# A change to a kernel

A Trainium2 kernel in Tile. Each change is traced through the code before it is run; then its result is given, and at the end why.

## The inputs

From the reference program:

~~~python
D_MODEL = 1024
BATCH = 1
SEQ = 1024
DEPTH = 2
N_A = DEPTH // 2
N_B = DEPTH - N_A
N_VRES = max(N_A - 1, 0)
HEAD_DIM = 64
N_HEADS = D_MODEL // HEAD_DIM
D_FF = 4 * D_MODEL
DECAY_LORA = 64
AAA_LORA = 64
MV_LORA = 32
GATE_LORA = 160
Q_BLOCK = 128
N_MOD = 6
NORM_EPS = 1e-6
GN_EPS = 64e-5
L2_EPS = 1e-12
kernel_name = 'yoco_rwkv7_fox_hybrid'
_drawn_inputs = setup_inputs
def setup_inputs(seed: int = 0) -> dict:
    key = jax.random.key(seed)
    keys = iter(jax.random.split(key, 48))
    f32 = jnp.float32
    def nrm(shape, scale):
        return jax.random.normal(next(keys), shape, f32) * scale
    def unif(shape, lo, hi):
        return jax.random.uniform(next(keys), shape, f32, lo, hi)
    D = D_MODEL
    return {
        'x': nrm((BATCH, SEQ, D), 1.0),
        'c': nrm((BATCH, D), 1.0),
        'mod_w': nrm((DEPTH, D, N_MOD * D), 0.2 * D ** -0.5),
        'mod_b': nrm((DEPTH, N_MOD * D), 0.01),
        'norm_mix_g': 1.0 + nrm((DEPTH, D), 0.02),
        'norm_mlp_g': 1.0 + nrm((DEPTH, D), 0.02),
        'mlp_up': nrm((DEPTH, D, D_FF), D ** -0.5),
        'mlp_down': nrm((DEPTH, D_FF, D), D_FF ** -0.5),
        'rw_mu': unif((N_A, 6, D), 0.0, 1.0),
        'rw_wr': nrm((N_A, D, D), D ** -0.5),
        'rw_wk': nrm((N_A, D, D), D ** -0.5),
        'rw_wv': nrm((N_A, D, D), D ** -0.5),
        'rw_wo': nrm((N_A, D, D), D ** -0.5),
        'rw_w0': unif((N_A, D), -6.0, 0.0),
        'rw_w1': nrm((N_A, D, DECAY_LORA), D ** -0.5),
        'rw_w2': nrm((N_A, DECAY_LORA, D), 0.1 * DECAY_LORA ** -0.5),
        'rw_a0': nrm((N_A, D), 0.1),
        'rw_a1': nrm((N_A, D, AAA_LORA), D ** -0.5),
        'rw_a2': nrm((N_A, AAA_LORA, D), 0.1 * AAA_LORA ** -0.5),
        'rw_g1': nrm((N_A, D, GATE_LORA), D ** -0.5),
        'rw_g2': nrm((N_A, GATE_LORA, D), GATE_LORA ** -0.5),
        'rw_kk': 0.85 + nrm((N_A, D), 0.02),
        'rw_ka': 1.0 + nrm((N_A, D), 0.02),
        'rw_rk': nrm((N_A, N_HEADS, HEAD_DIM), 0.1),
        'rw_lnw': 1.0 + nrm((N_A, D), 0.02),
        'rw_lnb': nrm((N_A, D), 0.01),
        'rw_v0': 1.0 + nrm((N_VRES, D), 0.02),
        'rw_v1': nrm((N_VRES, D, MV_LORA), D ** -0.5),
        'rw_v2': nrm((N_VRES, MV_LORA, D), 0.1 * MV_LORA ** -0.5),
        'kv_norm_g': 1.0 + nrm((D,), 0.02),
        'kv_mod_w': nrm((D, 2 * D), 0.2 * D ** -0.5),
        'kv_mod_b': nrm((2 * D,), 0.01),
        'kv_w': nrm((D, 2 * D + N_HEADS), D ** -0.5),
        'kv_fb': unif((N_HEADS,), 1.0, 5.0),
        'kv_kg': 1.0 + nrm((HEAD_DIM,), 0.02),
        'fx_wqg': nrm((N_B, D, 2 * D), D ** -0.5),
        'fx_qg': 1.0 + nrm((N_B, HEAD_DIM), 0.02),
        'fx_wo': nrm((N_B, D, D), D ** -0.5),
        'final_g': 1.0 + nrm((D,), 0.02),
    }
def setup_inputs(seed=0):
    import zlib
    import numpy as np
    out = dict(_drawn_inputs(seed))
    spreads = {}
    factors = {'norm_mix_g': 2.76,
     'rw_w1': 8.0,
     'rw_w2': 8.0,
     'rw_kk': 4.916,
     'rw_ka': 4.842,
     'rw_lnw': 5.403,
     'rw_lnb': 24.213,
     'kv_norm_g': 8.0,
     'kv_mod_b': 8.0,
     'kv_kg': 8.0,
     'fx_qg': 8.0,
     'final_g': 23.912,
     'norm_mlp_g': 3.259}
    for name, (base, spread) in spreads.items():
        noise = np.random.default_rng([zlib.crc32(name.encode()), seed]).standard_normal(out[name].shape)
        drawn = base * np.exp(spread * noise) if base else spread * noise
        out[name] = __import__('jax').numpy.asarray(drawn.astype(out[name].dtype))
    for name, factor in factors.items():
        out[name] = (out[name] * factor).astype(out[name].dtype)
    return out
~~~

## The kernel

This version passes the check below. Parts that the changes do not touch are left out, as marked.

~~~python
from contextlib import ExitStack
import concourse.bass as bass
import concourse.tile as tile
from concourse import mybir
F32 = mybir.dt.float32
F32R = mybir.dt.float32r
BF16 = mybir.dt.bfloat16
AF = mybir.ActivationFunctionType
ALU = mybir.AluOpType
AX = mybir.AxisListType
PSUM = bass.MemoryType.PSUM
T = 1024
HT = 512
D = 1024
KT = 8
NH = 16
HD = 64
# ... lines 18 to 55 left out
class K:
# ... lines 57 to 59 left out
    def tap(self, name, src):
        if name in self.dbg:
            self.nc.sync.dma_start(out=self.dbg[name], in_=src)
# ... lines 63 to 70 left out
    def bank(self):
        p, tag, n = self.banks[self.nbank % len(self.banks)]
        self.nbank += 1
        return p.tile([128, HT], F32, name=tag, tag=tag, bufs=n)
    def small(self):
        p, tag, n = self.smalls[self.nsmall % len(self.smalls)]
        self.nsmall += 1
        return p.tile([128, HT], F32, name=tag, tag=tag, bufs=n)
    def load_w(self, src, shape=(128, KT, 128)):
# ... lines 80 to 83 left out
        self.w_load = nc.sync.dma_start(out=raw, in_=src)
# ... lines 85 to 87 left out
    def mm3(self, ps, wh, wl, hs, k, first, last):
        mm = self.nc.tensor.matmul
        for p, (_, hh, hl) in zip(ps, hs):
            mm(out=p, lhsT=wh, rhs=hh[k], start=first, stop=False)
        for p, (_, hh, hl) in zip(ps, hs):
            mm(out=p, lhsT=wh, rhs=hl[k], start=False, stop=False)
        for p, (_, hh, hl) in zip(ps, hs):
            mm(out=p, lhsT=wl, rhs=hh[k], start=False, stop=last)
# ... lines 96 to 98 left out
    def beside(self, g, other, n):
        due = 0.0
        while True:
# ... lines 102 to 106 left out
            self.take(other, int(due))
            due -= int(due)
    def take(self, g, n):
        for _ in range(n):
            next(g, None)
    def proj(self, hs, src, mts, evac, lead=1):
        mts = list(mts)
        for g in [mts[:lead]] + [[m] for m in mts[lead:]]:
            w = [self.load_w(src(m)) for m in g]
            ps = [[self.bank() for _ in hs] for _ in g]
# ... lines 117 to 124 left out
    def split(self, out_h, out_l, src, eng=None):
        self.nc.scalar.copy(out=out_h, in_=src)
        (eng or self.nc.vector).tensor_tensor(out=out_l, in0=src, in1=out_h.bitcast(F32), op=ALU.subtract)
    def mod(self, src, n0, bcol, out):
        nc = self.nc
        mp, bufs, n = self.mod_pool
        for c in range(0, D, n):
            acc = mp.tile([128, n], F32, name="modacc", tag="modacc", bufs=2 if bufs > 5 else 1)
            for k in range(KT):
                w = mp.tile([128, n], F32, name="modw", tag="modw", bufs=bufs)
                self.mod_load = nc.sync.dma_start(out=w, in_=src[k * 128:(k + 1) * 128, n0 + c:n0 + c + n])
# ... lines 136 to 141 left out
            ps = self.small()
# ... lines 143 to 152 left out
    def gains(self, g, sc, out):
        self.nc.vector.scalar_tensor_tensor(out=out, in0=sc, scalar=1.0, in1=g, op0=ALU.add, op1=ALU.mult)
# ... lines 155 to 161 left out
    def rms_g(self, x, out, groups=(3, 7)):
        nc = self.nc
        ps = self.small()
# ... lines 165 to 177 left out
    def normed(self, x, rs, A, sh, hh, hl):
        nc = self.nc
        for k in range(KT):
            t = self.t()
            nc.vector.scalar_tensor_tensor(out=t, in0=x[k], scalar=A[:, k:k + 1], in1=rs, op0=ALU.mult, op1=ALU.mult)
            nc.scalar.activation(out=hh[k], in_=t, func=AF.Identity, bias=sh[:, k:k + 1])
            nc.vector.scalar_tensor_tensor(out=hl[k], in0=t, scalar=sh[:, k:k + 1], in1=hh[k].bitcast(F32), op0=ALU.add, op1=ALU.subtract)
    def pool(self, es, name, bufs=1, side="left", space=None):
        kw = dict(space=space) if space else {}
        return es.enter_context(self.tc.tile_pool(name=name, bufs=bufs, side=side, **kw))
    def run(self, stop=99):
        tc, nc, ap = self.tc, self.nc, self.ap
        V, S = nc.vector, nc.scalar
        with ExitStack() as es:
            cp = self.cp = self.pool(es, "const")
# ... lines 193 to 203 left out
            V.tensor_scalar(out=self.blk_m, in0=self.cst("blk"), scalar1=1.0 / HD, scalar2=None, op0=ALU.mult)
# ... lines 205 to 219 left out
            V.tensor_scalar(out=self.qg8, in0=self.col("qg"), scalar1=-HD ** -0.5, scalar2=None, op0=ALU.mult)
            self.md = cp.tile([128, 112], F32, name="md")
            self.A = cp.tile([128, 40], F32, name="A")
            self.G = cp.tile([128, 32], F32, name="G")
            dr = es.enter_context(tc.tile_pool(name="dram", bufs=1, space=bass.MemoryType.DRAM))
# ... lines 225 to 227 left out
            self.Vd = dt("Vd", [T, D])
# ... lines 229 to 233 left out
            self.Ld = dt("Ld", [2 * KT, 128, 8, HD])
            self.T16d = dt("T16d", [2 * KT, 2, 64, 256])
            self.gad = dt("gad", [128, T])
            self.tp = self.pool(es, "tmp", 4)
            self.wp = self.pool(es, "wring", 3)
            self.weng = nc.gpsimd
            pg = self.pool(es, "pg", space=PSUM)
            self.banks, self.nbank = [(pg, "pj", 2)], 0
            self.smalls, self.nsmall = [(pg, "pms", 1)], 0
            er = es.enter_context(ExitStack())
            zp = self.pool(er, "zp")
            self.zt = zp.tile([128, T], F32, name="zt")
            self.sv = zp.tile([128, KT, HD], F32, name="sv")
            self.pe = self.pool(er, "pe", space=PSUM)
            el = es.enter_context(ExitStack())
            rest, done, dense = self.phase_rwkv(el)
            units = self.phase_wkv(er, rest, done)
            e1 = es.enter_context(ExitStack())
            ed = es.enter_context(ExitStack())
            eg = es.enter_context(ExitStack())
            x = [None, None]
            wo = lambda m: ap["wo"][m]
            def beside():
                yield from dense
                el.close()
                self.xq = self.pool(e1, "x0", side="right")
# ... lines 260 to 262 left out
                    yield
                x[0] = self.load_x(self.xq, 0)
                hs = self.gated(0, self.hp)
                yield from self.proj([hs], wo, range(KT), self.residual(x, self.G[:, 0:8]), lead=2)
                yield from self.mlp(x, 0, (0,), self.hp, self.mid)
            m0 = beside()
            units(m0)
            xq, hp, md = self.xq, self.hp, self.mid
            er.close()
            if stop <= 2:
                return
            ex = es.enter_context(ExitStack())
# ... lines 275 to 281 stand in the diff
            hp1 = self.pool(eh, "hp1", 8)
            with ExitStack() as e2:
                self.mod_pool = self.pool(e2, "mp"), 2, D
                hs = self.gated(1, hp1)
                self.take(m0, self.ND[0])
                self.drain(self.proj([hs], wo, range(KT), self.residual(x, self.G[:, 0:8]), lead=2))
                m1 = self.mlp(x, 0, (1,), hp1, md)
                self.take(m1, 2)
                self.take(m0, self.ND[1])
                self.drain(m0)
                self.take(m1, 40)
                def mods():
                    for j in range(6):
                        yield from self.layer_mod(1, j)
                    for j in range(2):
                        yield from self.mod(ap["kvmodw"], j * D, PC["kvmodb"] + j * 8, self.md[:, 96 + j * 8:104 + j * 8])
                self.beside(mods(), m1, self.NMD)
                for o, j in ((16, 2), (24, 5)):
                    V.tensor_scalar(out=self.G[:, o:o + 8], in0=self.mdc(1, j), scalar1=1.0, scalar2=None, op0=ALU.add)
                self.gains(self.col("nmix1", 0, 8), self.mdc(1, 1), self.A[:, 16:24])
# ... lines 302 to 308 stand in the diff
                self.drain(m1)
            eg.close()
            for n in self.dbg:
                self.tap(n, getattr(self, n))
            if self.tap_x(x, stop, 3):
                ed.close()
                return
            ev = self.pool(e3, "evq", 2, side="right")
            def queries():
                yield from self.query(q0, ev)
                q1 = self.norm_half(x, 1, rs[1], self.A[:, 16:24], self.mdc(1, 0), hp)
                yield from self.query(q1, ev)
            q = queries()
            self.phase_kv(x, rs, kv, hp1, q, ev)
            eh.close()
            ex.close()
            if stop <= 4:
                return
            self.phase_fox(q, pg)
            e3.close()
            self.phase_out(x, hp, pg, es)
    def norm_half(self, x, j, rs, A, sh, hp):
        hh = [hp.tile([128, HT], F32R, name="hh", tag="hh") for k in range(KT)]
# ... lines 332 to 343 stand in the diff
    NMA = 7
    KL = 4
    RP = 0
    MK = 0
# ... lines 348 to 360 stand in the diff
        if stop == at:
            for j in range(2):
                for k in range(KT):
                    self.nc.sync.dma_start(out=self.ap["out"][k][:, j * HT:(j + 1) * HT], in_=x[j][k])
        return stop == at
    def load_x(self, pool, j):
        x = [pool.tile([128, HT], F32, name=f"x{j}{k}") for k in range(KT)]
        for k in range(KT):
            self.nc.sync.dma_start(out=x[k], in_=self.ap["xT"][k][:, j * HT:(j + 1) * HT])
        return x
    def phase_rwkv(self, es):
        tc, nc, ap = self.tc, self.nc, self.ap
        V, S, G = nc.vector, nc.scalar, nc.gpsimd
        hp1 = self.pool(es, "h1", side="right")
        ev = self.pool(es, "ev", 2, side="right")
        xj = self.pool(es, "xj", 8, side="right")
# ... lines 377 to 386 left out
        eh = ExitStack()
# ... lines 388 to 393 left out
        G.memset(self.zt[64:65], 1.0)
        with ExitStack() as ex:
            xp = self.pool(ex, "xin")
            x = [self.load_x(xp, 0), None]
            rs = [xp.tile([128, HT], F32, name=f"rs{j}") for j in range(2)]
            def norm_g(j):
                for k in range(KT):
                    if j == 0:
                        G.memset(h[0][k][:, 0:1], 0.0)
                    else:
                        G.tensor_copy(out=h[1][k][:, 0:1], in_=h[0][k][:, HT:HT + 1])
                    t = self.t()
                    V.scalar_tensor_tensor(out=t, in0=x[j][k], scalar=self.A[:, k:k + 1], in1=rs[j], op0=ALU.mult, op1=ALU.mult)
                    S.activation(out=h[j][k][:, 1:], in_=t, func=AF.Identity, bias=self.mdc(0, 0)[:, k:k + 1])
                    yield
            with ExitStack() as e2:
                self.mod_pool = self.pool(e2, "mp", side="right"), self.NMA, D
                self.rms(x[0], rs[0], range(KT))
# ... lines 412 to 414 left out
            ex.enter_context(tc.issue_after(self.mod_load.ins))
            self.drain(norm_g(0))
            self.mod_pool = self.pool(eh, "mp2", side="right"), self.NMW, D
            def second():
                x[1] = self.load_x(xp, 1)
                yield from self.rms_g(x[1], rs[1])
                yield from norm_g(1)
            k = self.stream(h, 0, 2, xj, ev, al, self.KL)
            self.take(k, self.KA)
            k = self.both(self.lora_wa(h, 0, lw, al), k, 1)
            self.take(k, self.NS0)
            def mods():
                for i in (2, 3, 4, 5):
                    yield from self.layer_mod(0, i)
                V.tensor_scalar(out=self.G[:, 0:8], in0=self.mdc(0, 2), scalar1=1.0, scalar2=None, op0=ALU.add)
                V.tensor_scalar(out=self.G[:, 8:16], in0=self.mdc(0, 5), scalar1=1.0, scalar2=None, op0=ALU.add)
                self.gains(self.col("nmlp0", 0, 8), self.mdc(0, 4), self.A[:, 8:16])
            m = mods()
            if self.MK:
                with tc.issue_after(self.w_load.ins):
                    self.take(m, 2)
            self.beside(second(), k, self.NS)
            for _ in k:
                self.take(m, self.MK)
        r = self.stream(h, 0, 1, xj, ev, al)
        if self.RP:
            with tc.high_priority():
# ... lines 442 to 448 stand in the diff
            self.take(v, self.N0)
            eh.close()
        def dense():
            yield from v
            yield from self.lora_wa(h, 1, lw, al)
            for i in (1, 2, 0):
                yield from self.stream(h, 1, i, xj, ev, al)
            yield from self.lora_g(h, 1, lw)
        def rest():
            for _ in self.both(self.lora_g(h, 0, lw), r, 3):
                self.take(m, 1)
# ... lines 460 to 462 left out
    def both(self, a, b, n):
        for _ in a:
            yield
            for _ in range(n):
                if next(b, 0) is None:
                    yield
        yield from b
    def lora_wa(self, h, j, lw, al):
        nc, S = self.nc, self.nc.scalar
        s = slice(j * HT, (j + 1) * HT)
        ps = self.bank()
# ... lines 474 to 479 left out
        S.activation(out=self.zt[0:64, s], in_=ps[0:64], func=AF.Tanh)
        S.copy(out=al[:, s], in_=ps[64:128])
    def lora_g(self, h, j, lw):
        nc, S = self.nc, self.nc.scalar
        s = slice(j * HT, (j + 1) * HT)
        ps = [self.bank() for _ in range(2)]
# ... lines 486 to 492 left out
        for a, p in ((g, ps[0]), (self.zt[96:128, s], ps[1][96:128])):
# ... lines 494 to 496 left out
    def stream(self, h, half, which, xj, ev, al, lead=2):
        nc, ap = self.nc, self.ap
        V, S, PE = nc.vector, nc.scalar, nc.tensor
        ident = self.cst("ident")
        j = half
        s = slice(j * HT, (j + 1) * HT)
        def e(n, b=2):
            return ev.tile([128, HT], F32, name=n, tag=n, bufs=b)
        def evac_v(m, j, ps):
# ... lines 506 to 508 left out
            pt = self.small()
            for i in range(4):
                PE.transpose(out=pt[:, i * 128:(i + 1) * 128], in_=v[:, i * 128:(i + 1) * 128], identity=ident)
            ptv = pt.rearrange("p (g c) -> p g c", c=HD)
            mean = ev.tile([128, 8], F32, name="vm", tag="vm")
            V.tensor_reduce(out=mean, in_=ptv, axis=AX.X, op=ALU.add)
            V.tensor_scalar(out=mean, in0=mean, scalar1=1.0 / HD, scalar2=None, op0=ALU.mult)
            vc = e("e1").rearrange("p (g c) -> p g c", c=HD)
            V.tensor_tensor(out=vc, in0=ptv, in1=mean[:, :, None].broadcast_to([128, 8, HD]), op=ALU.subtract)
            nc.sync.dma_start(
                out=self.Vd.rearrange("(a p) d -> p a d", p=128)[:, j * 4:(j + 1) * 4, m * 128:(m + 1) * 128],
# ... lines 520 to 524 left out
        st = []
        def evac_k(m, j, ps):
# ... lines 527 to 529 left out
            pn = self.small()
            PE.matmul(out=pn, lhsT=self.cst("blk"), rhs=kk, start=True, stop=True)
            V.tensor_scalar(out=kk, in0=pn, scalar1=1e-24, scalar2=None, op0=ALU.max)
            st.append((m, kr, kk))
            if len(st) < 2:
                return
            for m, kr, kk in st:
                S.activation(out=kk, in_=kk, func=AF.Ln)
            for m, kr, kk in st:
                S.activation(out=kk, in_=kk, func=AF.Exp, scale=-0.5)
            for m, kr, kk in st:
                a2, at, kp = ev.tile([64, 128], F32, name="a2", tag="a2"), e("e2", 1), e("e3", 1)
                nc.sync.dma_start(out=a2, in_=ap["a2"][m])
                pa = self.small()
                PE.matmul(out=pa, lhsT=a2, rhs=al[:, s], start=True, stop=True)
# ... lines 545 to 549 left out
                for dst, src in ((self.kkd, kk), (self.kpd, kp), (self.bd, at)):
                    nc.sync.dma_start(out=dst[m][:, s], in_=src)
            st.clear()
# ... lines 553 to 561 left out
        yield from self.proj([(j, hh, hl)], lambda m: ap[w][m], range(KT), evac, lead=lead)
    def shift(self, h):
        xx = self.t()
        self.nc.gpsimd.tensor_tensor(out=xx, in0=h[:, 0:HT], in1=h[:, 1:HT + 1], op=ALU.subtract)
        return xx
    def mix(self, h, xx, j, k):
        o = self.t()
        self.nc.vector.scalar_tensor_tensor(out=o, in0=xx, scalar=self.col("mu", j * 8 + k), in1=h[:, 1:HT + 1], op0=ALU.mult, op1=ALU.add)
        return o
    def phase_wkv(self, es, rest, done):
        tc, nc, ap = self.tc, self.nc, self.ap
        V, S, G, PE = nc.vector, nc.scalar, nc.gpsimd, nc.tensor
# ... lines 574 to 585 stand in the diff
        def erl(n, shape, bufs=2):
            return wa.tile(shape, F32, name=n, tag=n, bufs=bufs)
        def bank(n, bufs=1):
            return (self.pe if n == "pe" else pool["p"]).tile([128, 512], F32, name=n, tag=n, bufs=bufs)
        P = erl("P", [128, C, HD + 1], 1)
        V.memset(P[:, :, 0:1], 1.0)
        carry = erl("carry", [128, W], 1)
        V.memset(carry, 1.0)
        V.memset(carry[:, 0:W:HD], 0.0)
        mask = self.cst("mask")[:, None, :]
        c3 = lambda a: a.rearrange("p (c t) -> p c t", t=HD)
        def each(lhs, rhs, rows=64, r0=0, o0=0, n=64, ps=None):
            ps = ps if ps is not None else bank("pl", 2)
            for c in range(C):
                for e in range(2):
                    b, o = e * 64 + r0, e * 64 + o0
                    PE.matmul(out=ps[o:o + rows, c * n:(c + 1) * n], lhsT=lhs(b, c), rhs=rhs(b, c), start=True, stop=True)
                if c == 3 and n == 64:
                    yield
            yield
# ... lines 606 to 624 stand in the diff
            V.tensor_tensor_scan(out=Pi, data0=carry, data1=Pi, initial=0.0, op0=ALU.mult, op1=ALU.add)
            S.activation(out=P[:, :, 1:], in_=c3(Pi), func=AF.Exp, scale=-DECAY)
            S.activation(out=Pi, in_=Pi, func=AF.Exp, scale=DECAY)
            pc = erl("pc", [128, C], 3)
            G.tensor_copy(out=pc, in_=P[:, :, HD])
            V.scalar_tensor_tensor(out=bk[:, :, 0], in0=bk[:, :, 0], scalar=0.5, in1=c3(Pi), op0=ALU.mult, op1=ALU.mult)
            V.scalar_tensor_tensor(out=ar[:, 0], in0=ar[:, 0], scalar=-1.0, in1=P[:, :, 0:64], op0=ALU.mult, op1=ALU.mult)
            lb = erl("lb", [128, C, HD])
            ps = yield from each(lambda b, c: bk[b:b + 64, c, 0], lambda b, c: ar[b:b + 64, 0, c], ps=bank("pe"))
# ... lines 634 to 641 stand in the diff
            lblk = erl("lblk", [64, 16, 16], 1)
            for h in range(2):
                for b in range(4):
                    q, r = (h * 4 + b) * C, h * 64 + b * 16
                    nc.sync.dma_start(out=lblk[q:q + C], in_=self.Ld[u, r:r + 16, :, b * 16:(b + 1) * 16].rearrange("s c t -> c s t"))
            ti, tm = erl("ti", [64, 2, 16, 16], 1), erl("tm", [64, 64], 1)
            tT = ti[:, 1]
            G.memset(tT, 0.0)
            G.memset(tT.rearrange("p a b -> p (a b)")[:, 0:256:17], 1.0)
            for s in range(15):
                n = 15 - s
                t3 = tm[:, :n * (s + 1)].rearrange("p (a b) -> p a b", b=n)
                V.tensor_tensor(out=t3, in0=lblk[:, s:s + 1, s + 1:].broadcast_to([64, s + 1, n]), in1=tT[:, 0:s + 1, s:s + 1].broadcast_to([64, s + 1, n]), op=ALU.mult)
                V.tensor_tensor(out=tT[:, 0:s + 1, s + 1:], in0=tT[:, 0:s + 1, s + 1:], in1=t3, op=ALU.add)
            S.copy(out=ti[:, 0], in_=tT.rearrange("p a b -> p b a"))
            nc.sync.dma_start(out=self.T16d[u].rearrange("i q f -> q i f"), in_=ti.rearrange("p i a b -> p i (a b)"))
            w.update(ar=ar, bk=bk, lb=lb, pc=pc, kr=kr)
        def late(u, w):
            j, p, ts = where(u)
            ar, bk, lb = w["ar"], w["bk"], w["lb"]
            tt, ta = lng("tt", [128, C, HD]), lng("ta", [128, C, 32], 1)
            dn, dT = pool["d"][u % 2]
            for h in range(2):
                for b in range(4):
                    q, r = (h * 4 + b) * C, slice(h * 64 + b * 16, h * 64 + (b + 1) * 16)
# ... lines 667 to 674 stand in the diff
                for c in range(4):
                    for e in range(2):
                        PE.matmul(out=pss[e][:, c * 128:(c + 1) * 128], lhsT=bk[H[e], q * 4 + c].rearrange("p i t -> p (i t)"), rhs=ar[H[e], :, q * 4 + c], start=True, stop=True)
                    if c % 2:
                        yield
                for e in range(2):
                    V.tensor_tensor(out=sc[:, q * 4:(q + 1) * 4, e].rearrange("p c i t -> p c (i t)"), in0=pss[e].rearrange("p (c t) -> p c t", t=128),
                                    in1=mask.broadcast_to([128, 4, 128]), op=ALU.mult)
            ps = bank("pl", 2)
            for c in range(C):
                for e in range(2):
                    PE.matmul(out=ps[H[e], c * HD:(c + 1) * HD], lhsT=sc[64:128, c, e, 0], rhs=uv[64:128, c, e], start=True, stop=True)
                if c % 4 == 3:
                    yield
            xk = sc[:, :, 0, 0]
            S.copy(out=xk, in_=c3(ps))
            x1 = lng("x1", [128, C, HD], 1)
            ps = yield from each(lambda b, c: lb[b:b + 64, c], lambda b, c: dn[b:b + 64, c])
            V.tensor_tensor(out=x1, in0=ps, in1=self.cst("mask16")[:, None, :].broadcast_to([128, C, HD]), op=ALU.mult)
            ps = yield from each(lambda b, c: dT[b:b + 32, c, 0:32], lambda b, c: x1[b:b + 32, c, 0:32], rows=32, n=32)
            for e in range(2):
                r = slice(e * 64, e * 64 + 32)
# ... lines 697 to 703 stand in the diff
                S.copy(out=x2[r], in_=ps[r])
            ps = yield from each(lambda b, c: x2[b:b + 32, c], lambda b, c: tt[b:b + 32, c, 32:64], rows=32, r0=32, n=32)
            for e in range(2):
                r = slice(e * 64, e * 64 + 32)
                S.copy(out=tt[r, :, 32:64], in_=ps[r])
            bv = lng("bv", [128, W], 1)
            nc.sync.dma_start(out=two(bv), in_=pair(self.VTd, p, ts))
            ps = bank("pl", 2)
            PE.matmul(out=ps, lhsT=self.cst("blk"), rhs=w["kr"], start=True, stop=True)
            yield
            V.tensor_tensor(out=bv, in0=ps, in1=bv, op=ALU.mult)
            nc.sync.dma_start(out=pair(self.bvd, p, ts), in_=two(bv))
            bkt = lng("bkt", [128, C, 2, HD])
            for h, copy in ((0, S.copy), (4, V.tensor_copy)):
                ps = bank("pl", 2)
                for c in range(4):
                    PE.transpose(out=ps[:, c * 128:(c + 1) * 128], in_=bk[:, h + c].rearrange("p i t -> p (i t)"), identity=ident)
                yield
                copy(out=bkt[:, h:h + 4].rearrange("p c e d -> p (c e d)"), in_=ps)
            w.update(uv=uv, sc=sc, xk=xk, bkt=bkt, tt=tt)
        def chain(u, w):
# ... lines 725 to 784 stand in the diff
        self.ngated = 0
# ... lines 786 to 792 stand in the diff
            ps = self.small()
            PE.matmul(out=ps, lhsT=self.blk_m, rhs=rs, start=True, stop=True)
            yield
# ... lines 796 to 803 stand in the diff
                V.scalar_tensor_tensor(out=y[:, c], in0=y[:, c], scalar=self.col("lnw", p + q), in1=rs[:, c], op0=ALU.mult, op1=ALU.mult)
                V.scalar_tensor_tensor(out=y[:, c], in0=y[:, c], scalar=self.col("lnb", p + q), in1=bv[:, c], op0=ALU.add, op1=ALU.add)
                PE.matmul(out=ps[:, c], lhsT=g2[:, 0], rhs=ga, start=True, stop=False)
                PE.matmul(out=ps[:, c], lhsT=g2[96:128, 1], rhs=self.zt[96:128, ts], start=False, stop=True)
                yield
            V.tensor_tensor(out=y, in0=y, in1=ps, op=ALU.mult)
            nc.sync.dma_start(out=pair(self.yd, p, ts), in_=two(y))
            self.ngated += 1
        ws = [{} for _ in range(2 * KT)]
        def step(gens):
            for _ in range(self.NR):
                for g in gens:
# ... lines 816 to 819 left out
        def units(beside):
# ... lines 821 to 824 left out
            pool.update(s=self.pool(es, "wkv", 2), p=self.pool(es, "pm", space=PSUM))
            pool["d"] = [(pool["s"].tile([128, C, HD], F32, name=f"dn{i}", bufs=1), pool["s"].tile([128, C, HD], F32, name=f"dT{i}", bufs=1)) for i in range(2)]
            for pr in pool["d"]:
                for d in pr:
                    G.memset(d, 0.0)
            self.beside(late(0, ws[0]), beside, self.NP[2])
            last = iter(())
            for u in range(2 * KT):
# ... lines 833 to 840 left out
                gens = [[pg, self.PR, 0.0], [last, self.NG8 if u == 8 else self.NG, 0.0], [beside, self.NA if u < self.UA else self.NC if u < self.UC else self.NB, 0.0]]
                ch = chain(u, ws[u])
                while True:
                    with tc.high_priority():
                        ins = next(ch, None)
                    if ins is None:
                        break
                    with ExitStack() as ea:
                        for i in ins:
                            if i is not None and self.GATE:
                                ea.enter_context(tc.issue_after(i.ins))
                        step(gens)
                self.drain(pg)
                self.drain(last)
                last = gate(u, ws[u])
            self.drain(last)
# ... lines 857 to 870 left out
    def out_fox(self, x, j, hp):
# ... lines 872 to 878 left out
        yield from self.proj([(j, hh, hl)], lambda m: self.ap["fwo"][m], range(KT), self.residual(x, self.G[:, 16:24]))
    def mlp(self, x, l, js, hp, md):
        nc, ap = self.nc, self.ap
        hs = []
        for j in js:
            rs = md.tile([128, HT], F32, name="mr", tag="mr", bufs=2)
            yield from self.rms_g(x[j], rs)
            hs.append(self.norm_half(x, j, rs, self.A[:, 8 + 16 * l:16 + 16 * l], self.mdc(l, 3), hp))
        gain = self.G[:, 8 + 16 * l:16 + 16 * l]
# ... lines 888 to 896 left out
        def down(c):
            ms = [[(j, [mid[c * 2 + k, j][0] for k in range(2)], [mid[c * 2 + k, j][1] for k in range(2)]) for j in js]][0]
            evac = self.residual(x, gain)
            for q in range(2):
                wh, wl = self.load_w(ap["down"][l][c * 2 + q], (128, 2, 4, 128))
                for i in range(4):
                    ps = [self.bank() for _ in js]
# ... lines 904 to 913 left out
    def evac_norm(self, ev, dst, gain, n):
        nc = self.nc
        V, S, PE = nc.vector, nc.scalar, nc.tensor
        st = []
        def f(m, j, ps):
            sq = ev.tile([128, HT], F32, name="sq", tag="sq", bufs=3)
            S.activation(out=sq, in_=ps, func=AF.Square)
            pn = self.small()
            PE.matmul(out=pn, lhsT=self.blk_m, rhs=sq, start=True, stop=True)
            st.append((m, j, ps, pn, ev.tile([128, HT], F32, name="rn", tag="rn", bufs=3), sq))
            if len(st) < n:
                return
            for m, j, ps, pn, rn, sq in st:
                S.activation(out=rn, in_=pn, func=AF.Ln, bias=self.eps)
            for m, j, ps, pn, rn, sq in st:
                S.activation(out=rn, in_=rn, func=AF.Exp, scale=-0.5)
            for m, j, ps, pn, rn, sq in st:
# ... lines 931 to 934 left out
                for d, src in zip(dst, o):
                    nc.sync.dma_start(out=d[m][:, j * HT:(j + 1) * HT], in_=src.bitcast(F32))
            st.clear()
# ... lines 938 to 949 left out
    def phase_kv(self, x, rs, kv, hp1, q, ev):
        tc, nc, ap = self.tc, self.nc, self.ap
        V, S, PE = nc.vector, nc.scalar, nc.tensor
        ident = self.cst("ident")
        with ExitStack() as es:
            fp = self.pool(es, "fgate", 1)
            self.rms(x[1], rs[1])
            self.take(q, self.NK)
# ... lines 958 to 960 left out
            def evac(m, j, ps):
# ... lines 962 to 966 left out
                pt = self.small()
                for i in range(4):
                    PE.transpose(out=pt[:, i * 128:(i + 1) * 128], in_=v[:, i * 128:(i + 1) * 128], identity=ident)
                pt = pt.rearrange("p (a e d) -> p a e d", e=2, d=HD)
                for e2, n in ((0, "qh"), (1, "ql")):
                    o = er(n).rearrange("p (a i d) -> p a i d", i=2, d=HD)
# ... lines 973 to 975 left out
            hs = [kv, self.norm_half(x, 1, rs[1], self.A[:, 32:40], self.md[:, 96:104], hp1)]
            mts = [m for i in range(KT) for m in (i, KT + i)]
            g = self.proj(hs, lambda m: (ap["wk2"][m] if m < KT else ap["wv2"][m - KT]), mts, evac, lead=self.LK)
            self.take(g, 16 * self.LK + 8)
            wf, wfl = self.load_w(ap["wf"], (128, KT, NH))
            ps = [self.bank() for _ in range(2)]
# ... lines 982 to 991 left out
            self.take(g, 16)
            pt = self.small()
            for i in range(8):
                PE.transpose(out=pt[:, i * NH:(i + 1) * NH], in_=fx[:, i * 128:(i + 1) * 128], identity=ident[0:NH, 0:NH])
# ... lines 996 to 998 left out
            self.take(g, 8)
            pc = self.small()
            PE.matmul(out=pc[:, 0:128], lhsT=self.cst("tri"), rhs=lf2, start=True, stop=True)
            PE.matmul(out=pc[:, 128:256], lhsT=self.cst("ones"), rhs=lf2, start=True, stop=True)
            tot = fp.tile([128, 9, NH], F32, name="tot", tag="tot", bufs=1)
            V.memset(tot[:, 0], 0.0)
            V.tensor_copy(out=tot[:, 1:], in_=pc[:, 128:256].rearrange("p (a h) -> p a h", h=NH))
# ... lines 1006 to 1008 left out
            V.tensor_tensor(out=F, in0=pc[:, 0:128], in1=tot[:, 0:8].rearrange("p a h -> p (a h)"), op=ALU.add)
# ... lines 1010 to 1014 left out
            for i in range(2):
                for j in range(2):
                    self.take(g, 8)
                    fr = er("qh")
                    pt = self.small()
                    for a in range(4):
                        t = j * 4 + a
                        PE.transpose(out=pt[0:NH, a * 128:(a + 1) * 128], in_=nf[:, i, t * NH:(t + 1) * NH], identity=ident)
# ... lines 1023 to 1025 left out
    def phase_fox(self, q, pg):
        with ExitStack() as ea:
            wp = self.pool(ea, "att0", 2)
            psa = self.pool(ea, "psa", 1, space=PSUM)
            self.banks = [(pg, "pj", 2)]
            self.smalls = [(pg, "pms", 1)]
            self.take(q, self.NF0)
            self.beside(self.attend(0, wp, psa), q, self.NQ)
            self.drain(q)
    def phase_out(self, x, hp, pg, es):
        with ExitStack() as em:
            md = self.pool(em, "mid1", 3, side="right")
            def first():
                yield from self.out_fox(x, 0, hp)
                yield from self.mlp(x, 1, (0,), hp, md)
            m0 = first()
            with ExitStack() as ea:
                wp = self.pool(ea, "att1", 2)
                psa = self.pool(ea, "psa1", 1, space=PSUM)
                self.beside(self.attend(1, wp, psa), m0, self.NM)
            px = self.pool(es, "px2", space=PSUM)
            self.banks = [(pg, "pj", 2)] * 2 + [(px, "pk", 4)] * 4
            self.smalls = [(pg, "pms", 1), (px, "pmt", 1)]
            hp1 = self.pool(es, "hp1", 8)
            md1 = self.pool(es, "mid2", 6)
            self.take(m0, self.NF)
            self.drain(self.out_fox(x, 1, hp1))
            m1 = self.mlp(x, 1, (1,), hp1, md1)
            self.take(m1, 2)
            self.drain(m0)
        self.take(m1, 100)
        fin = self.pool(es, "fin", 8)
# ... lines 1058 to 1066 left out
    def attend(self, half, wp, psa):
        tc, nc = self.tc, self.nc
        V, S, G, PE = nc.vector, nc.scalar, nc.gpsimd, nc.tensor
# ... lines 1070 to 1072 left out
        hq = slice(s0, s0 + HT)
        def load(h):
            p, e = divmod(h, 2)
            rows = slice(e * 64, (e + 1) * 64)
# ... lines 1077 to 1081 left out
            G.memset(qa[64:66].bitcast(F32), 1.0)
# ... lines 1083 to 1090 left out
        def scores(ops, t, l, Ps):
# ... lines 1092 to 1094 left out
            q = slice(t * 128, (t + 1) * 128)
# ... lines 1096 to 1100 left out
            for i in range(ns):
                o = psa.tile([128, 512], F32, name="ps", tag="ps", bufs=2)
                ps.append(o)
                PE.matmul(out=o[:, 0:r], lhsT=qs[:, q], rhs=kh[:, i * n:i * n + r], start=True, stop=False)
                PE.matmul(out=o[:, 0:r], lhsT=qa[:, q], rhs=ka[:, i * n:i * n + r], start=False, stop=i < ns - 1)
                if i == ns - 1:
                    PE.matmul(out=o[:, n - 128:n], lhsT=self.identb, rhs=self.maskqk, start=False, stop=True)
# ... lines 1108 to 1111 left out
            if b == 0:
                G.memset(P[:, w:], 0.0)
# ... lines 1114 to 1119 left out
        def values(ops, j, Ps, o, e, then):
# ... lines 1121 to 1123 left out
            def products(k, th, tl):
                for i in range(2):
                    c = slice(i * 256, (i + 1) * 256)
                    PE.matmul(out=po, lhsT=va[:, k + i], rhs=th[:, c], start=k + i == 0, stop=False)
                    PE.matmul(out=po, lhsT=va[:, k + i], rhs=tl[:, c], start=False, stop=k + i == n - 1)
                if k + 2 < n:
                    return
                main, low = slice(e * 64, (e + 1) * 64), slice((1 - e) * 64, (2 - e) * 64)
                s = slice(j * 256, (j + 1) * 256)
# ... lines 1133 to 1136 left out
            for k in range(0, n, 2):
                pt = psa.tile([128, 512], F32, name="pt", tag="pt", bufs=2)
                for i in range(2):
                    for b in range(2):
                        PE.transpose(out=pt[:, i * 256 + b * 128:i * 256 + (b + 1) * 128], in_=Ps[b][:, (k + i) * 128:(k + i + 1) * 128], identity=ident)
# ... lines 1142 to 1148 left out
        def finish(h, l, o):
# ... lines 1150 to 1154 left out
            ps = self.small()
            PE.transpose(out=ps[0:4, 0:128], in_=r1, identity=ident)
# ... lines 1157 to 1164 left out
            for u in range(2):
                nc.sync.dma_start(out=rb[u * 64:(u + 1) * 64], in_=self.rd[h - 1 + u:h + u, hq].broadcast_to([64, HT]))
            G.tensor_tensor(out=rb, in0=rb, in1=g, op=ALU.mult)
            G.tensor_tensor(out=o, in0=o, in1=rb, op=ALU.mult)
# ... lines 1169 to 1171 left out
        for h in range(NH):
# ... lines 1173 to 1177 left out
            for j in range(2):
                Ps = []
                yield from scores(ops, 2 * j, l, Ps)
                if next(prev, 0) is None:
# ... lines 1182 to 1188 left out
    def phase_final(self, x, j, pool):
        nc = self.nc
        rs = self.rs[j]
# ... lines 1192 to 1195 left out
        yield from self.rms_g(x[j], rs, (3, 6, 7))
        for k in [i for p in zip(range(n), range(n, 2 * n)) for i in p] + list(range(2 * n, KT)):
            yield
            if k < n:
                t = y[k]
                nc.gpsimd.tensor_tensor(out=t, in0=t, in1=rs, op=ALU.mult)
            else:
                t = pool.tile([128, HT], F32, name="yf", tag="yf")
                nc.vector.scalar_tensor_tensor(out=t, in0=x[j][k], scalar=self.col("fing", k), in1=rs, op0=ALU.mult, op1=ALU.mult)
            nc.sync.dma_start(out=self.ap["out"][k][:, j * HT:(j + 1) * HT], in_=t)
def layout(inputs):
# ... lines 1207 to 1233 left out
    return {
# ... lines 1235 to 1240 left out
        "w2": split8(np.concatenate([g["rw_w2"][0], g["rw_w0"]], 0)),
# ... lines 1242 to 1264 left out
~~~

## The check

Each version is built for the chip and then run in the instruction-level simulator with its race detector on. The run must end, and the outputs must be finite and agree with the reference within bounds. A version can fail by a data race, a semaphore race, a deadlock, NaN or inf, wrong values, a read of memory that it has not written, or a refusal by the build. The simulator fills memory that was never written with NaN and refuses most reads of bytes that still belong to an earlier tile. Tile gives a tile its slot at its first write; tiles of one tag take their slots in the order in which the code first writes them, while other ready work may be reordered; a deadlock over slots is found when the kernel is built.

## Change 1, to the kernel above

~~~diff
--- before.py
+++ after.py
@@ -275,7 +275,8 @@
             px = self.pool(ex, "px", space=PSUM)
             self.banks = [(pg, "pj", 2)] * 2 + [(px, "pk", 4)] * 4
             self.smalls = [(pg, "pms", 1), (px, "pmt", 1)]
-            x[1] = self.load_x(self.pool(es, "x1"), 1)
+            xq1 = self.pool(es, "x1")
+            x[1] = self.load_x(xq1, 1)
             e3 = es.enter_context(ExitStack())
             hp2 = self.pool(e3, "hp2", 8)
             eh = es.enter_context(ExitStack())
@@ -302,7 +303,7 @@
                 self.gains(self.col("nmlp1", 0, 8), self.mdc(1, 4), self.A[:, 24:32])
                 self.gains(self.col("kvg", 0, 8), self.md[:, 104:112], self.A[:, 32:40])
                 self.take(m1, 100)
-                rs = self.rs = [xq.tile([128, HT], F32, name=f"rs{j}") for j in range(2)]
+                rs = self.rs = [xq1.tile([128, HT], F32, name=f"rs{j}") for j in range(2)]
                 self.rms(x[0], rs[0])
                 kv = self.norm_half(x, 0, rs[0], self.A[:, 32:40], self.md[:, 96:104], hp)
                 q0 = self.norm_half(x, 0, rs[0], self.A[:, 16:24], self.mdc(1, 0), hp2)
@@ -332,12 +333,12 @@
         hl = [hp.tile([128, HT], F32R, name="hl", tag="hl") for k in range(KT)]
         self.normed(x[j], rs, A, sh, hh, hl)
         return j, hh, hl
-    N0 = 17
+    N0 = 33
     NR = 4
     NMD = 4.5
     SG = 2
     EF = 1
-    NG8 = 0.8
+    NG8 = 1.6
     UA = 7
     UC = 10
     NMW = 5
@@ -348,13 +349,13 @@
     KA = 16
     NS0 = 40
     NS = 1.5
-    NA = 2.2
+    NA = 4.4
     NW = (2, 2)
-    NB = 5.4
-    NC = 3
+    NB = 10.8
+    NC = 6
     NP = (3, 3, 3)
-    PR = 2.2
-    NG = 2
+    PR = 4.6
+    NG = 4
     ND = (20, 40)
     GATE = True
     def tap_x(self, x, stop, at):
@@ -442,7 +443,7 @@
                 self.take(r, 1)
             self.take(r, 16)
         else:
-            self.take(r, 17)
+            self.take(r, 33)
         v = self.stream(h, 0, 0, xj, ev, al)
         def done():
             self.banks, self.smalls = banks, smalls
@@ -574,12 +575,13 @@
         ident = self.cst("ident")
         H = (slice(0, 64), slice(64, 128))
         C = 8
+        Q, N = 4, 2
         W = C * HD
         def where(u):
-            j, g, q = u // 8, u % 8 // 2, u % 2
-            return j, 2 * g, slice(j * HT + q * 256, j * HT + (q + 1) * 256)
-        two = lambda a: a.rearrange("p (q t) -> p q t", q=2)
-        pair = lambda d, p, ts: d[p:p + 2, :, ts].rearrange("q p t -> p q t")
+            j, g, q = u // 8, u % 8 // 4, u % 4
+            return j, Q * g, slice(j * HT + q * 128, j * HT + (q + 1) * 128)
+        two = lambda a: a.rearrange("p (q t) -> p q t", q=Q)
+        pair = lambda d, p, ts: d[p:p + Q, :, ts].rearrange("q p t -> p q t")
         wa, pool = self.pool(es, "wkva", 2), {}
         def lng(n, shape, bufs=2):
             return pool["s"].tile(shape, F32, name=n, tag=n, bufs=bufs)
@@ -606,19 +608,19 @@
             return ps[:, 0:C * n].rearrange("p (c t) -> p c t", t=n)
         def early(u, w):
             j, p, ts = where(u)
-            w2 = erl("w2", [65, 2, 128], 1)
-            nc.sync.dma_start(out=w2, in_=ap["w2"][p:p + 2].rearrange("q k n -> k q n"))
+            w2 = erl("w2", [65, Q, 128], 1)
+            nc.sync.dma_start(out=w2, in_=ap["w2"][p:p + Q].rearrange("q k n -> k q n"))
             ar = erl("ar", [128, 2, C, HD], 3)
             bk = erl("bk", [128, C, 2, HD])
             nc.sync.dma_start(out=two(ar[:, 0].rearrange("p c t -> p (c t)")), in_=pair(self.kkd, p, ts))
             for i, src in enumerate((self.bd, self.kpd)):
-                for q in range(2):
-                    nc.sync.dma_start(out=bk[:, q * 4:(q + 1) * 4, i], in_=src[p + q, :, ts].rearrange("p (c t) -> p c t", t=HD))
+                for q in range(Q):
+                    nc.sync.dma_start(out=bk[:, q * N:(q + 1) * N, i], in_=src[p + q, :, ts].rearrange("p (c t) -> p c t", t=HD))
             nc.sync.dma_start(out=two(ar[:, 1].rearrange("p c t -> p (c t)")), in_=pair(self.Rd, p, ts))
             Pi = erl("sg", [128, W], self.SG)
             ps = bank("pe")
-            for q in range(2):
-                PE.matmul(out=ps[:, q * 256:(q + 1) * 256], lhsT=w2[:, q], rhs=self.zt[0:65, ts], start=True, stop=True)
+            for q in range(Q):
+                PE.matmul(out=ps[:, q * 128:(q + 1) * 128], lhsT=w2[:, q], rhs=self.zt[0:65, ts], start=True, stop=True)
             yield
             S.activation(out=Pi, in_=ps, func=AF.Tanh, scale=0.5)
             G.tensor_scalar(out=Pi, in0=Pi, scalar1=0.5, scalar2=0.5, op0=ALU.mult, op1=ALU.add)
@@ -634,8 +636,8 @@
             V.tensor_tensor(out=lb, in0=ps, in1=mask[:, :, 0:64].broadcast_to([128, C, HD]), op=ALU.mult)
             nc.sync.dma_start(out=self.Ld[u], in_=lb)
             kr = erl("sg", [128, W], self.SG)
-            for i in range(2):
-                q = slice(i * 4, i * 4 + 4)
+            for i in range(Q):
+                q = slice(i * N, i * N + N)
                 V.scalar_tensor_tensor(out=c3(kr)[:, q], in0=bk[:, q, 1], scalar=self.col("rk", p + i), in1=ar[:, 1, q], op0=ALU.mult, op1=ALU.mult)
             G.tensor_tensor(out=bk[:, :, 1], in0=bk[:, :, 1], in1=c3(Pi), op=ALU.mult)
             G.tensor_tensor(out=ar[:, 1], in0=ar[:, 1], in1=P[:, :, 1:], op=ALU.mult)
@@ -667,8 +669,8 @@
                     for i, d in enumerate((dn, dT)):
                         nc.sync.dma_start(out=d[r, :, b * 16:(b + 1) * 16], in_=self.T16d[u, i, q:q + C].rearrange("c (a b) -> a c b", b=16))
             uv = lng("uv", [128, C, 2, HD])
-            for q in range(2):
-                nc.sync.dma_start(out=uv[64:128, q * 4:(q + 1) * 4], in_=self.Vd[ts, (p + q) * 128:(p + q + 1) * 128].rearrange("(c s) (e d) -> s c e d", s=64, d=HD))
+            for q in range(Q):
+                nc.sync.dma_start(out=uv[64:128, q * N:(q + 1) * N], in_=self.Vd[ts, (p + q) * 128:(p + q + 1) * 128].rearrange("(c s) (e d) -> s c e d", s=64, d=HD))
             sc = lng("sc", [128, C, 2, 2, HD])
             for q in range(2):
                 pss = [bank("pl", 2) for e in range(2)]
@@ -697,7 +699,7 @@
                 V.tensor_tensor(out=ta[r], in0=ps[r], in1=dn[r, :, 0:32], op=ALU.add)
             ps = yield from each(lambda b, c: x1[b:b + 64, c], lambda b, c: dT[b:b + 64, c])
             V.tensor_tensor(out=tt, in0=ps, in1=dT, op=ALU.add)
-            x2 = lng("x2", [128, C, 32], 1)
+            x2 = x1[:, :, 0:32]
             ps = yield from each(lambda b, c: lb[b:b + 32, c, 32:64], lambda b, c: ta[b:b + 32, c], rows=32, o0=32, n=32)
             for e in range(2):
                 r = slice(e * 64 + 32, e * 64 + 64)
@@ -725,60 +727,65 @@
             j, p, ts = where(u)
             ar, uv, sc, xk, bkt, tt, pc = (w[n] for n in ("ar", "uv", "sc", "xk", "bkt", "tt", "pc"))
             yp = bank("py")
-            old = self.sv[:, p:p + 2]
+            old = self.sv[:, p:p + Q]
             begin, end = ts.start == 0, ts.stop == T
-            of = lambda a: a.rearrange("p (q c) d -> p q c d", q=2)
-            pc, xk = pc.rearrange("p (q c) -> p q c", q=2), of(xk)
+            of = lambda a: a.rearrange("p (q c) d -> p q c d", q=Q)
+            pc, xk = pc.rearrange("p (q c) -> p q c", q=Q), of(xk)
             us = [of(uv[0:64, :, e]) for e in range(2)]
             def small(n, bufs=2):
-                return lng(n, [128, 2, HD], bufs)
+                return lng(n, [128, Q, HD], bufs)
             def scaled(st, c):
                 sp = small("sp")
-                G.tensor_tensor(out=sp, in0=st, in1=pc[:, :, c:c + 1].broadcast_to([128, 2, HD]), op=ALU.mult)
+                G.tensor_tensor(out=sp, in0=st, in1=pc[:, :, c:c + 1].broadcast_to([128, Q, HD]), op=ALU.mult)
                 return sp
             def state():
-                return bank("pq")[:, 0:128].rearrange("p (q d) -> p q d", q=2)
+                return bank("pq")[:, 0:Q * HD].rearrange("p (q d) -> p q d", q=Q)
             def both(ps, lhs, rhs, start, stop):
                 for e in range(2):
                     ins = PE.matmul(out=ps[H[e]], lhsT=lhs[H[e]], rhs=rhs[H[e]], start=start, stop=stop)
                 return ins
             st = None if begin else old
             sp = None if begin else scaled(old, 0)
-            for c in range(4):
-                first, last = begin and c == 0, end and c == 3
-                ys = [yp[:, (q * 4 + c) * HD:(q * 4 + c + 1) * HD] for q in range(2)]
+            ins = None
+            for c in range(N):
+                first, last = begin and c == 0, end and c == N - 1
+                ys = [yp[:, (q * N + c) * HD:(q * N + c + 1) * HD] for q in range(Q)]
                 xs = xk[:, :, c]
                 if not first:
                     ps = state()
-                    for q in range(2):
-                        ins = both(ps[:, q], ar[:, 0, q * 4 + c], st[:, q], True, True)
-                    for q in range(2):
-                        both(ys[q], st[:, q], ar[:, 1, q * 4 + c], c + q == 0, False)
+                    with ExitStack() as ea:
+                        if ins is not None:
+                            ea.enter_context(tc.issue_after(ins.ins))
+                        for q in range(Q):
+                            ins = both(ps[:, q], ar[:, 0, q * N + c], st[:, q], True, True)
+                    for q in range(Q):
+                        both(ys[q], st[:, q], ar[:, 1, q * N + c], c + q == 0, False)
                     x = small("xs")
                     ins2 = V.tensor_tensor(out=x, in0=ps, in1=xs, op=ALU.add)
                     xs = x
                     yield ins, ins2
                 ps = state()
-                for q in range(2):
-                    ins = both(ps[:, q], tt[:, q * 4 + c], xs[:, q], True, True)
+                for q in range(Q):
+                    ins = both(ps[:, q], tt[:, q * N + c], xs[:, q], True, True)
                 S.copy(out=us[0][:, :, c], in_=ps[H[0]])
                 yield ins, V.tensor_copy(out=us[1][:, :, c], in_=ps[H[1]])
                 ins2 = None
                 if not last:
                     ps = state()
-                    st = small("st", 3) if c < 3 else old
-                    for q in range(2):
+                    st = small("st", 2) if c < N - 1 else old
+                    for q in range(Q):
                         for e in range(2):
-                            PE.matmul(out=ps[H[e], q], lhsT=bkt[:, q * 4 + c, e], rhs=uv[:, q * 4 + c, e], start=True, stop=True)
+                            ins = PE.matmul(out=ps[H[e], q], lhsT=bkt[:, q * N + c, e], rhs=uv[:, q * N + c, e], start=True, stop=True)
                         if first:
                             ins2 = V.tensor_scalar(out=st[:, q], in0=ps[:, q], scalar1=pc[:, q, c:c + 1], scalar2=None, op0=ALU.mult)
                         else:
                             ins2 = V.scalar_tensor_tensor(out=st[:, q], in0=ps[:, q], scalar=pc[:, q, c:c + 1], in1=sp[:, q], op0=ALU.mult, op1=ALU.add)
-                    if c < 3:
+                    if c < N - 1:
                         sp = scaled(st, c + 1)
-                for q in range(2):
-                    for e in range(2):
-                        ins = PE.matmul(out=ys[q][H[e]], lhsT=uv[:, q * 4 + c, e], rhs=sc[:, q * 4 + c, e, 1], start=first and q == 0, stop=c + q == 4)
+                with tc.issue_after(ins.ins):
+                    for q in range(Q):
+                        for e in range(2):
+                            ins = PE.matmul(out=ys[q][H[e]], lhsT=uv[:, q * N + c, e], rhs=sc[:, q * N + c, e, 1], start=first and q == 0, stop=c == N - 1 and q == Q - 1)
                 yield ins, ins2
             w["y"] = y = lng("y", [128, W], 1)
             S.copy(out=y, in_=yp)
@@ -786,7 +793,7 @@
         def gate(u, w):
             j, p, ts = where(u)
             y, bv, rs = w["y"], self.t(), self.t()
-            ga = lng("ga", [128, 256], 1)
+            ga = lng("ga", [128, 128], 1)
             nc.sync.dma_start(out=ga, in_=self.gad[:, ts])
             nc.sync.dma_start(out=two(bv), in_=pair(self.bvd, p, ts))
             S.activation(out=rs, in_=y, func=AF.Square)
@@ -796,8 +803,8 @@
             S.activation(out=rs, in_=ps, func=AF.Ln, bias=self.gneps)
             S.activation(out=rs, in_=rs, func=AF.Exp, scale=-0.5)
             ps = self.small()
-            for q in range(2):
-                c = slice(q * 256, (q + 1) * 256)
+            for q in range(Q):
+                c = slice(q * 128, (q + 1) * 128)
                 g2 = lng("g2", [128, 2, 128], 1)
                 nc.sync.dma_start(out=g2[:, 0], in_=ap["g2"][p + q][0:128])
                 nc.sync.dma_start(out=g2[96:128, 1], in_=ap["g2"][p + q][128:160])
~~~

### Trace

**Step 1. The hunks in order.**
- `xq1` names the "x1" pool. `rs` moves from `xq` to `xq1`: two [128,512] F32 tiles, 4 KiB per partition.
- Constants: N0 17→33, NG8, NA, NB, NC and NG doubled, PR 2.2→4.6, `self.take(r, 17)`→33.
- `where`, `two`, `pair`: a unit becomes 4 head pairs by 128 positions instead of 2 by 256. `Q, N = 4, 2`, and C stays 8.
- `early`: `w2` is [65,4,128], with new loops for the loads, the decay matmul and `kr`.
- `late`: the `uv` load has 4 pieces. `x2` becomes a view of `x1`.
- `chain`: Q/N loops, `st` bufs 3→2, `pq` uses 256 columns, two `issue_after` blocks, new stop flag on `py`.
- `gate`: `ga` is [128,128], and the loop runs 4 times.

**Step 2. Unit indexing.** u=0 gives j 0, p 0, ts 0:128. u=3 gives ts 384:512. u=4 gives p 4, ts 0:128. u=8 gives j 1, p 0, ts 512:640. u=15 gives p 4, ts 896:1024. Each (p, time) pair occurs once, and time rises for each p. `begin` holds at u=0 and 4, `end` at 11 and 15. u=8 reads the `sv[:, 0:4]` that u=3 left. Half 0 is still units 0 to 7.

**Step 3. Shapes in early.** `two` splits 512 into 4×128, and `pair` gives [128,4,128]. `bk[:, q*N:(q+1)*N, i]` is [128,2,64], and 128 positions split into c=2. The decay output `ps[:, q*128:(q+1)*128]` covers columns 0 to 511 over q=0..3, with K=65, M=128 and N=128. Each matmul is a complete group, so a later `start=True` clears only bits that nobody still needs. Chunk index q*2+c agrees among `ar`, `bk`, `uv`, `pc` and `kr`. `carry` resets every 64 columns, so the scan does not see the regrouping.

**Step 4. Unchanged `range(2)` in late.** Does `for q in range(2)` with `q * 4 + c` still fit? There q is only half of the eight chunks, used identically for `bk`, `ar` and `sc`. All eight are written, and the same holds for `bkt` and the T16d pieces `q:q + C`.

**Step 5. `x2 = x1[:, :, 0:32]`.** Is x1 still wanted when x2 is written? Its reads are `x1[b:b + 32, c, 0:32]` for `ta` and `x1[b:b + 64, c]` for `tt`. Both come earlier in the code than `S.copy(out=x2[r], in_=ps[r])`. The x2 write also needs a later product made from `ta`. The tile is the same, so Tile sees the write-after-read. x2 rows e*64+32..63 are written and exactly those are read back with `r0=32`. Nothing reads x1 as x1 afterwards, so the alias is harmless.

**Step 6. `py` accumulation in chain.** Non-begin unit: `both(ys[q], ..., c + q == 0, False)` starts only at c=0, q=0, once per 64-partition half. By the Trainium skill's PSUM page, that clears the whole bank's bits for the written quadrants. The q=1..3 matmuls and c=1 then overwrite their own columns, and the `uv`/`sc` matmul adds. Begin unit, c=0: `start=first and q == 0` does the clearing, and c=1 overwrites columns with clear bits, then adds. `ys` offsets (q*2+c)*64 reach 448, so 512 is filled. The stop flag falls at c=1, q=3, the last trip.

**Step 7. `pq` and the state.** `state()` takes 256 of 512 columns. Each product is start and stop alone. `ps[:, q]` is read by VectorE while the next q is written in the same bank; Tile serialises two engines on a bank. With N=2, c=0 allocates `st`, and c=1 writes `old`. There is one `st` per unit, so two slots suffice. `sp` is made twice: from `old` and from `st`. On a begin unit the c=0 state skips `sp` through `first`, and c=1 uses `scaled(st, 1)`. At u=11 and 15 `last` skips the update.

**Step 8. New `issue_after` edges.** Could they close a cycle? At c=0 `ins` is None and no edge is added. At c=1 `ins` is the last Y matmul of c=0. The later block uses the `bkt` or, when last, the `tt` matmul. Both are already traced and on PE, and neither block contains a yield, so other generators' instructions do not enter. Every edge points backward in code. Y at c=0 needs `py`, which the previous unit's `y` copy frees. That copy needs the older gate, which was drained a unit earlier. No cycle appears.

**Step 9. Producers before consumers.** early(0) now reads Rd for m=0..3, and late(0) reads Vd for m=0..3. With lead 2, 16 steps for the first group and 8 for each later m give 32, and the 33rd step emits the fourth evacuation, if 17 covered two before. Proj's inner lines are left out. For later units, chain yields halve (12→6, begin 11→5) while rates double. Over units 0 to 6 the old count was 80×2.2=176 and the new one is 40×4.4=176. late has 16 yields, and at 3 each that takes 48 steps of `dense` before unit 0. The remaining ~31 steps of v therefore finish before units 4 to 7 need m=4..7. For half 1, early(8) needs roughly 31 + lora_wa + 64 + 33, about 136 if lora_wa is 8. About 197 have run by unit 6. The next need, v m=3, comes near 200 against about 224 by unit 7. Lines 833 to 840, which place these calls, are left out.

**Step 10. `rest` after the longer `take(r, 33)`.** r has 16 fewer steps left, so `take(m, 1)` runs 16 times fewer, while `done()` closes the pool of m. About 31 plus lora_g's steps remain for four modulations of about eight steps. Whether a drain follows is in lines 460 to 462, left out; the count itself shows no shortage.

**Step 11. gate.** `ga` and `zt[96:128, ts]` are 128 wide. `ps[:, c]` groups complete one after another. `lnw` index p+q ends at 7. The gate has 5 yields; at u=8, 1.6×6 gives nine steps, enough. `pms` has one slot held over 4 yields. Another generator's write there waits for the gate's final multiply, which depends on nothing that generator traces from that write on, so ready gate work proceeds.

**Step 12. Space and rs.** w2 adds 1024 B. In the "wkv" pool sp, xs and st add 1024, 1024 and 512, while x2 and ga give back 1024 and 512: net 1024. Growth is 2 KiB, and 4 KiB leaves "x0", which opens while these pools live. Before "x0" opens the 2 KiB is extra; the total cannot be formed. `xq1` belongs to `es`, so `rs` outlives `phase_final`, and `self.rms(x[0], rs[0])` writes before reads.

**Step 13. Weighing.** No printed line yields a fault. The riskiest new access is early(0)'s read of Rd for four m, closed by `self.take(r, 33)`; next is the x2 alias, closed by the order of the two x1 products. Residual risks are unseen pacing lines and space. A pass is forecast.

Verdict before the run: it passes the check (chance of passing: 82 in 100).

### Result

The version passed the check. It also gave the right result on a Trainium2 chip.

## Why change 1 passed

A near version produced NaN or inf:

~~~text
NonfiniteError: Rd_91 has 32768 nan elements, 50%
~~~

From that version to this one:

~~~diff
--- before.py
+++ after.py
@@ -334,5 +334,5 @@
         self.normed(x[j], rs, A, sh, hh, hl)
         return j, hh, hl
-    N0 = 17
+    N0 = 33
     NR = 4
     NMD = 4.5
@@ -444,5 +444,5 @@
             self.take(r, 16)
         else:
-            self.take(r, 17)
+            self.take(r, 33)
         v = self.stream(h, 0, 0, xj, ev, al)
         def done():
~~~

The riskiest spot is the first unit's input. With `Q, N = 4, 2`, `early(0)` reads `self.Rd` through `pair`: `d[p:p + Q, :, ts]` with p 0, hence [128,4,128], 65536 elements. The old read needed only two head pairs, which `self.take(r, 17)` supplied: `stream` has lead 2, so by the trace's count the first two blocks of m take 16 steps, and the next step emits their evacuation. At 8 steps for each further block, four need 32, and the 33rd emits the last, as `self.take(r, 33)` asks.

The near version kept 17. Its message counts 32768 NaN, 50%: exactly two of four blocks, likely m=2 and m=3 not yet written when the read was issued. The line that stores Rd is not printed; that `r` fills it is inferred from its name and this count.

`self.take(v, self.N0)` with `N0 = 33` does the same for `self.Vd`, which `late(0)` reads with `range(Q)`. That failure is not shown alone (not run), since Rd is met first.

The deciding rule is Tile's: a dependency can only be traced on a write already issued, so the generator must have emitted every block before the read. That unwritten memory is NaN comes from the check.

The trace in hindsight. The forecast was right. Step 9 decided it: it named four blocks of Rd and Vd before the first unit, counted 32 steps and made the 33rd emit the fourth evacuation; the near version's 50% agrees.

Recounted: 80×2.2 and 40×4.4 both give 176; `late` has 16 yields; the "wkv" pool grows by a net 1024 B.

Step 9 rested on left-out lines of `proj` and on the pacing at lines 833 to 840. Step 10 guessed the steps of a modulation and the drain; step 11 has all of `gate` in print, but its nine steps rested on the left-out lines 816 to 819 of `step`; step 12 could not form the space total. The pass settles that space sufficed, that no slot cycle arose and that the pacing reached half 1's reads in time.

To carry over. When a unit of work is regrouped to read more blocks of a DRAM tensor that another generator fills, recount how many steps of that generator are taken before the first read, for each tensor read.
